# A change to a kernel

A Trainium2 kernel in Tile. Each change is traced through the code before it is run; then its result is given, and at the end why.

## The inputs

From the reference program:

~~~python
D_MODEL = 1024
BATCH = 1
SEQ = 2048
DEPTH = 2
HEAD_DIM = 64
N_Q_HEADS = 8
N_KV_HEADS = 2
Q_PER_KV = N_Q_HEADS // N_KV_HEADS
ATTN_WIDTH = N_Q_HEADS * HEAD_DIM
KV_WIDTH = N_KV_HEADS * HEAD_DIM
WINDOW = 128
ATTN_BLOCK = 128
ROPE_DIM = HEAD_DIM // 4
ROPE_THETA = 500000.0
N_SG_GROUPS = 8
SG_GROUP_DIM = 64
SG_WIDTH = N_SG_GROUPS * SG_GROUP_DIM
SG_CHUNK = 128
EVEN_GATE_WIDTH = ATTN_WIDTH + SG_WIDTH
EVEN_SPLITS = tuple(int(s) for s in np.cumsum([ATTN_WIDTH, KV_WIDTH, KV_WIDTH, SG_WIDTH, SG_WIDTH]))
EVEN_IN_WIDTH = EVEN_SPLITS[-1] + EVEN_GATE_WIDTH
RNN_WIDTH = D_MODEL
RNN_HEADS = 8
RNN_HEAD_DIM = RNN_WIDTH // RNN_HEADS
CONV_WIDTH = 4
CONV_PAD = (2, 1)
RG_LRU_C = 8.0
ODD_IN_WIDTH = 2 * RNN_WIDTH
N_EVEN = (DEPTH + 1) // 2
N_ODD = DEPTH // 2
DEEPNORM_ALPHA = (2 * DEPTH) ** 0.25
DEEPNORM_BETA = (8 * DEPTH) ** -0.25
LN_EPS = 1e-5
NEG_INF = -1e30
kernel_name = "hybrid_swa_gmlp_rglru_deepnorm_encoder"
_first_inputs = setup_inputs
~~~

The reference program's inputs, by name, type and shape:

~~~text
x: float32 [1, 2048, 1024]
c: float32 [1, 1024]
positions: int32 [1, 2048]
ada_w: float32 [2, 1024, 3072]
ada_b: float32 [2, 3072]
ln_g: float32 [2, 1024]
ln_b: float32 [2, 1024]
ev_w_in: float32 [1, 1024, 2816]
ev_w_out: float32 [1, 1024, 1024]
ev_sink: float32 [1, 8]
ev_sg_ln_g: float32 [1, 512]
ev_sg_ln_b: float32 [1, 512]
ev_sg_w: float32 [1, 8, 128, 128]
ev_sg_b: float32 [1, 8, 128]
od_w_in: float32 [1, 1024, 2048]
od_conv_w: float32 [1, 4, 1024]
od_conv_b: float32 [1, 1024]
od_w_a: float32 [1, 2, 8, 128, 128]
od_b_a: float32 [1, 2, 1024]
od_w_x: float32 [1, 2, 8, 128, 128]
od_b_x: float32 [1, 2, 1024]
od_lam: float32 [1, 2, 1024]
od_w_out: float32 [1, 1024, 1024]
~~~

## The kernel

This version passes the check below. Parts that the changes do not touch are left out, as marked.

~~~python
from contextlib import ExitStack
import concourse.bass as bass
import concourse.tile as tile
from concourse import mybir
from concourse._compat import with_exitstack
F32 = mybir.dt.float32
F32R = mybir.dt.float32r
I32 = mybir.dt.int32
AF = mybir.ActivationFunctionType
ALU = mybir.AluOpType
AX = mybir.AxisListType
PSUM = bass.MemoryType.PSUM
DRAM = bass.MemoryType.DRAM
S = 2048
D = 1024
KD = D // 128
C = 512
NT = S // C
ALPHA = 4.0 ** 0.25
EPS = 1e-5
BIG = 8e30
INV_FREQ = (1.0, 0.1939227432012558, 0.03760603070259094, 0.007292664609849453, 0.0014142135623842478,
            0.00027424818836152554, 5.3182957344688475e-05, 1.0313385246263351e-05)
PI = 3.14159265358979323846
PI_CLAMP = 3.1415925
BATCH = 2
NEL = 6
def two_pi_pieces(scale):
    from fractions import Fraction
    two_pi = Fraction("6.283185307179586476925286766559005768394338798750211641949889") * scale
    e = 0
    while Fraction(2) ** e <= two_pi:
        e += 1
    pieces = []
    rest = two_pi
    for _ in range(5):
        e -= 12
        n = int(rest / Fraction(2) ** e)
        pieces.append(float(n * Fraction(2) ** e))
        rest -= n * Fraction(2) ** e
    return pieces
@with_exitstack
def kernel_body(
    ctx: ExitStack,
    tc: tile.TileContext,
    x: bass.AP,
    c: bass.AP,
# ... lines 48 to 63 left out
    od_b_a: bass.AP,
    od_w_x: bass.AP,
    od_b_x: bass.AP,
    od_lam: bass.AP,
    od_w_out: bass.AP,
    out: bass.AP,
):
    nc = tc.nc
    act = nc.scalar.activation
    tt = nc.vector.tensor_tensor
    ts = nc.vector.tensor_scalar
    stt = nc.vector.scalar_tensor_tensor
    load = nc.sync.dma_start
    store = nc.sync.dma_start
    xs = x[0]
    left = nc.default_side
    right = "right" if left == "left" else "left"
    def pool(stack, name, side=None, bufs=1, space=None):
        kw = {} if space is None else {"space": space}
        if side is not None:
            kw["side"] = side
        return stack.enter_context(tc.tile_pool(name=name, bufs=bufs, reuse_waits="tile", **kw))
    const = pool(ctx, "const")
    dram = ctx.enter_context(tc.tile_pool(name="scratch", bufs=1, space=DRAM))
    h_d = []
    o_d = []
    for t in range(NT):
        h_d.append([])
        for i in range(2):
            hd = dram.tile([128, KD, C], F32, name=f"h_d{t}_{i}")
            h_d[t].append(hd)
        od = dram.tile([128, 4, C], F32, name=f"o_d{t}")
        o_d.append(od)
    x1_d = dram.tile([S, D], F32, name="x1_d")
    y_d = dram.tile([128, KD, S], F32, name="y_d")
    b_d = dram.tile([128, KD, S], F32, name="b_d")
    wo_d = []
    for i in range(16):
        wd = dram.tile([128, 2, C], F32, name=f"wo_d{i}")
        wo_d.append(wd)
    w_d = []
    for i in range(40):
        wd = dram.tile([128, 2, C], F32, name=f"w_d{i}")
        w_d.append(wd)
    ident = const.tile([128, 128], F32, name="ident")
    ident_r = const.tile([128, 128], F32R, name="ident_r")
    ones = const.tile([128, 128], F32, name="ones")
    nhalf = const.tile([128, 8], F32, name="nhalf")
    cond = const.tile([128, KD], F32, name="cond")
    vcol0 = const.tile([128, 56], F32, name="vcol0")
    vcol1 = const.tile([128, 88], F32, name="vcol1")
    shift = const.tile([128, 2, KD], F32, name="shift")
    scale = const.tile([128, 2, KD], F32, name="scale")
    psp = const.tile([128, 16], F32, name="psp")
    nsp = const.tile([128, 16], F32, name="nsp")
    hbx = const.tile([128, 16], F32, name="hbx")
    carry_f = const.tile([128, KD], F32, name="carry_f")
    halo_x = const.tile([128, KD, 4], F32, name="halo_x")
    halo_g = const.tile([128, KD, 2], F32, name="halo_g")
    first_h = const.tile([128, NT, KD], F32, name="first_h")
    first_a = const.tile([128, NT, KD], F32, name="first_a")
    def rsqrt_eps(dst, src, mul):
        n = dst.shape[-1]
        nc.gpsimd.tensor_scalar(out=dst, in0=src, scalar1=mul, scalar2=EPS, op0=ALU.mult, op1=ALU.add)
        nc.gpsimd.tensor_tensor(out=dst, in0=dst, in1=nhalf[:, 0:n], op=ALU.pow)
    def split(hi, lo, src):
        act(out=hi, in_=src, func=AF.Copy)
        tt(out=lo, in0=src, in1=hi.bitcast(F32), op=ALU.subtract)
    def mm3(ps, ahi, alo, bhi, blo, first, last):
        nc.tensor.matmul(ps, lhsT=ahi, rhs=bhi, start=first, stop=False)
        nc.tensor.matmul(ps, lhsT=ahi, rhs=blo, start=False, stop=False)
        nc.tensor.matmul(ps, lhsT=alo, rhs=bhi, start=False, stop=last)
    def bank(p, tag, shape=(128, C)):
        t = p.tile(list(shape), F32, tag=tag, name=tag)
        return t
    def modulation(mp, pp, tag, layer, part, n, gate=None):
        c0 = part * D + n * C
        acc = mp.tile([128, C], F32, tag="macc", bufs=2, name="macc")
        for k2 in range(KD // 2):
            aw = mp.tile([128, 2, C], F32, tag=tag, name="aw")
# ... lines 144 to 150 left out
        ps = bank(*pp)
        if part == 2:
            brow = mp.tile([1, C], F32, tag="brow", bufs=1, name="brow")
# ... lines 154 to 167 left out
    sa = ctx.enter_context(ExitStack())
    sb = ExitStack()
    ap = pool(sb, "attn", right)
    pj = pool(sb, "apj", bufs=2, space=PSUM)
# ... lines 172 to 177 left out
    posi = ap.tile([16, 128], I32, name="posi")
    load(out=posi, in_=positions.rearrange("o (b p) -> (o b) p", p=128))
    crow = ap.tile([8, 128], F32, name="crow")
# ... lines 181 to 185 left out
    vrow0 = ap.tile([56, 128], F32, name="vrow0")
# ... lines 187 to 189 left out
    nsink = ap.tile([128, 8], F32, name="nsink")
    nc.gpsimd.dma_start(out=nsink, in_=ev_sink.broadcast_to([128, 8]))
    ps = bank(px, "px")
    nc.tensor.transpose(ps[:, 0:8], crow, ident[0:8, 0:8])
    act(out=cond, in_=ps[:, 0:8], func=AF.Silu)
    class Ring:
        def __init__(self, p, tag, bufs):
            self.p, self.t, self.b = p, tag, bufs
        def tile(self, shape, dt, tag=None, bufs=None, name=None):
            if tag == "aw":
                tag, bufs = self.t, self.b
            r = self.p.tile(shape, dt, tag=tag, bufs=bufs, name=name)
            return r
    def modulation_rows(n):
        c0 = D + n * C
        ps = bank(pj, "pj")
        for k2 in range(KD // 2):
            aw = ap.tile([128, 2, C], F32, tag="P", bufs=4, name="awr")
# ... lines 208 to 211 left out
        row = ap.tile([1, C], F32, tag="qs", bufs=1, name="mrow")
        act(out=row, in_=ps[0:1, :], func=AF.Copy)
        ps = bank(psc, "psc")
# ... lines 215 to 218 left out
        stt(out=scale[:, 0, 4 * n:4 * n + 4], in0=ps[:, 0:4], scalar=1.0, in1=vcol0[:, v0:v0 + 4], op0=ALU.add,
            op1=ALU.add)
    cos_t = ap.tile([128, 16, 8], F32, name="cos_t")
    sin_t = ap.tile([128, 16, 8], F32, name="sin_t")
    mask = ap.tile([128, 384], F32, name="mask")
    posf = ap.tile([16, 128], F32, name="posf")
    nc.vector.tensor_copy(posf, posi)
    ps = bank(px, "px")
    nc.tensor.transpose(ps[:, 0:16], posf, ident[0:16, 0:16])
    ang = ap.tile([128, 16, 8], F32, name="ang")
    for i in range(8):
        ts(out=ang[:, :, i], in0=ps[:, 0:16], scalar1=INV_FREQ[i], scalar2=None, op0=ALU.mult)
    angl = ap.tile([128, 16, 8], F32, name="angl")
    turn = ap.tile([128, 16, 8], F32, name="turn")
    tmp = ap.tile([128, 16, 8], F32, name="tmp")
# ... lines 234 to 236 left out
        ts(out=turn, in0=ang, scalar1=1.0 / (2.0 * PI * lev), scalar2=magic, op0=ALU.mult, op1=ALU.add)
        ts(out=turn, in0=turn, scalar1=-magic, scalar2=None, op0=ALU.add)
# ... lines 239 to 241 left out
    tt(out=ang, in0=ang, in1=angl, op=ALU.add)
    ts(out=turn, in0=ang, scalar1=PI, scalar2=-2.0 * PI, op0=ALU.is_gt, op1=ALU.mult)
    ts(out=tmp, in0=ang, scalar1=-PI, scalar2=2.0 * PI, op0=ALU.is_lt, op1=ALU.mult)
    tt(out=ang, in0=ang, in1=turn, op=ALU.add)
    tt(out=ang, in0=ang, in1=tmp, op=ALU.add)
    ts(out=ang, in0=ang, scalar1=PI_CLAMP, scalar2=-PI_CLAMP, op0=ALU.min, op1=ALU.max)
    act(out=sin_t, in_=ang, func=AF.Sin)
    stt(out=turn, in0=ang, scalar=-1.0, in1=ang, op0=ALU.mult, op1=ALU.max)
    ts(out=turn, in0=turn, scalar1=-1.0, scalar2=PI / 2.0, op0=ALU.mult, op1=ALU.add)
    act(out=cos_t, in_=turn, func=AF.Sin)
    ps = bank(px, "px")
# ... lines 253 to 258 left out
    wqh = jp.tile([128, KD, 768], F32R, name="wqh")
    wql = jp.tile([128, KD, 768], F32R, name="wql")
    for k in range(KD):
        raw = jp.tile([128, 768], F32, tag="raw", bufs=2, name="raw")
        load(out=raw, in_=ev_w_in[0, k * 128:k * 128 + 128, 0:768])
        split(wqh[:, k], wql[:, k], raw)
    ts(out=nsink, in0=nsink, scalar1=-1.0, scalar2=None, op0=ALU.mult)
# ... lines 266 to 270 left out
    kT = ap.tile([128, 3, S], F32R, name="kT")
    vt = ap.tile([128, S // 128, 128], F32, name="vt")
    NB = S // 128
# ... lines 274 to 276 left out
    def build(u):
        t, uu = divmod(u, 2)
        hT = ([], [])
        for k2 in range(4):
            xp = jp.tile([128, 2, 256], F32, tag="xp", bufs=2, name="xp")
            load(out=xp, in_=xs[u * 256:u * 256 + 256, k2 * 256:k2 * 256 + 256].rearrange("(b p) f -> p b f", p=128))
            hi = jp.tile([128, 2, 256], F32R, tag="act", bufs=18, name="hhi")
            lo = jp.tile([128, 2, 256], F32R, tag="act", bufs=18, name="hlo")
# ... lines 285 to 288 left out
            h = jp.tile([128, 2, 256], F32, tag="hm", bufs=2, name="hm")
# ... lines 290 to 300 left out
    def project(blk):
        if blk >= NB:
            return
        hT = hTs[blk // 2]
        sl = slice(blk % 2 * 128, blk % 2 * 128 + 128)
# ... lines 306 to 312 left out
        qk = ap.tile([128, 10, 64], F32, tag="qk", bufs=4, name="qk")
# ... lines 314 to 317 left out
        rot = ap.tile([128, 4, 10, 8], F32, tag="rot", bufs=2, name="rot")
# ... lines 319 to 331 left out
        ks = ap.tile([128, 3, 128], F32R, tag="ks", bufs=2, name="ks")
# ... lines 333 to 335 left out
        tt(out=ks[:, 2, :].rearrange("p (k d) -> p k d", k=2), in0=kf, in1=kd[:, :, 0, :].bitcast(F32),
           op=ALU.subtract)
        ps = bank(px, "px")
# ... lines 339 to 342 left out
    def window(blk):
        lo_b = max(blk - 1, 0)
        return lo_b, min(blk + 2, NB) - lo_b
    def scores(blk):
# ... lines 347 to 349 left out
        W = nb * 128
# ... lines 351 to 353 left out
        qs = ap.tile([128, 8, 128], F32R, tag="qs", bufs=1, name="qs")
        qt = ap.tile([128, 8, 128], F32R, tag="qT", bufs=2, name="qT")
        nm = ap.tile([128, 8], F32, tag="nm", bufs=2, name="nm")
        rs = ap.tile([128, 8], F32, tag="rs", bufs=2, name="rs")
        es = ap.tile([128, 8], F32, tag="es", bufs=2, name="es")
        P = []
# ... lines 360 to 367 left out
        for kv in range(2):
            hs = slice(4 * kv, 4 * kv + 4)
            p = ap.tile([128, 4, 384], F32, tag="P", bufs=4, name="P")
# ... lines 371 to 391 left out
    def values(blk):
        lo_b, nb = window(blk)
        P = Pb.pop(blk)
        ops = bank(po, "po")
        for j in range(nb):
# ... lines 397 to 400 left out
            pt = ap.tile([128, 2, C], F32, tag="PT", bufs=2, name="PT")
            if j % 2 == 0:
                act(out=pt, in_=ps, func=AF.Copy)
            else:
                nc.vector.tensor_copy(pt, ps)
            for kv in range(2):
                nc.tensor.matmul(ops[64 * kv:64 * kv + 64, :], lhsT=vt[:, lo_b + j, 64 * kv:64 * kv + 64],
                                 rhs=pt[:, kv], start=(j == 0), stop=(j == nb - 1))
        t, b = divmod(blk, 4)
        o = ap.tile([128, 4, 128], F32, tag="oq", bufs=2, name="oq")
        act(out=o, in_=ops.rearrange("p (g n) -> p g n", g=4), func=AF.Copy)
        store(out=o_d[t][:, :, b * 128:b * 128 + 128], in_=o)
    build(0)
    project(0)
# ... lines 415 to 418 left out
    for blk in range(NB):
        scores(blk + 1)
        values(blk)
        project(blk + 3)
        if blk % 2 == 0 and blk + 4 < NB:
            build((blk + 4) // 2)
        if blk + 3 == NB - 1:
            spj.close()
    sb.close()
    cp = pool(sa, "work", left)
    pj = pool(sa, "pj", bufs=4, space=PSUM)
    pm = pool(sa, "pm", bufs=4, space=PSUM)
    def act_pair():
        hi = cp.tile([128, 2, C], F32R, tag="act", bufs=13, name="ahi")
        lo = cp.tile([128, 2, C], F32R, tag="act", bufs=13, name="alo")
        return hi, lo
    def wunit(srcs, perm=False):
        raw = cp.tile([128, C], F32, tag="raw", bufs=3, name="raw")
        for dst, src in srcs(raw):
            load(out=dst, in_=src)
        hl = cp.tile([128, 2, C], F32R, tag="hl", bufs=8, name="hl")
        if perm:
            v = [hl[:, i].rearrange("p (i u d) -> p i u d", u=2, i=4) for i in range(2)]
            split(v[0], v[1], raw.rearrange("p (u i d) -> p i u d", u=2, i=4))
        else:
            split(hl[:, 0], hl[:, 1], raw)
        return hl
    def banks():
        return [bank(pj, "pj") for _ in range(4)]
    def job_cm(unit, hT):
        ps = banks()
        for k in range(KD):
            hl = unit(k)
            for i in range(4):
                sl = slice(i * 128, i * 128 + 128)
                mm3(ps[i], hl[:, 0, sl], hl[:, 1, sl], hT[0][k], hT[1][k], k == 0, k == KD - 1)
        return ps
    def job_tm(unit, hT):
        ps = banks()
        for k in range(KD):
            hl = unit(k)
            for b in range(4):
                sl = slice(b * 128, b * 128 + 128)
                mm3(ps[b], hT[0][k][:, sl], hT[1][k][:, sl], hl[:, 0], hl[:, 1], k == 0, k == KD - 1)
        return ps
    def norm_rows(p, z, dst, g_bc, b_bc):
        st6 = p.tile([128, 2, 6], F32, tag="st6", bufs=2, name="st6")
        for n in range(2):
            nc.vector.bn_stats(st6[:, n, :], z[:, n * C:n * C + C])
        mv = p.tile([128, 2], F32, tag="mv", bufs=2, name="mv")
        nc.vector.bn_aggr(mv, st6.rearrange("p a b -> p (a b)"))
        rstd = p.tile([128, 1], F32, tag="rstd", bufs=2, name="rstd")
        rsqrt_eps(rstd, mv[:, 1:2], 1.0)
        stt(out=z, in0=z, scalar=mv[:, 0:1], in1=g_bc, op0=ALU.subtract, op1=ALU.mult)
        stt(out=z, in0=z, scalar=rstd, in1=b_bc, op0=ALU.mult, op1=ALU.add)
        store(out=dst, in_=z)
    sd = ExitStack()
    bp = pool(sd, "sgate", right)
    g_bc = bp.tile([128, D], F32, name="g_bc")
    b_bc = bp.tile([128, D], F32, name="b_bc")
    gate0 = bp.tile([128, D], F32, name="gate0")
    gate1 = bp.tile([128, D], F32, name="gate1")
    gates = (gate0, gate1)
    load(out=g_bc, in_=ln_g[0:1, :].broadcast_to([128, D]))
    load(out=b_bc, in_=ln_b[0:1, :].broadcast_to([128, D]))
    wsT = bp.tile([128, 8, 128], F32, name="wsT")
    bias_sg = bp.tile([128, 4, 128], F32, name="bias_sg")
    for g in range(2):
        wr = bp.tile([128, 4, 128], F32, tag="wsr", bufs=1, name="wsr")
        load(out=wr, in_=ev_sg_w[0, 4 * g:4 * g + 4].rearrange("g p q -> p g q"))
        ps = bank(pm, "pm")
        for i in range(4):
            nc.tensor.transpose(ps[:, i * 128:i * 128 + 128], wr[:, i, :], ident)
        act(out=wsT[:, 4 * g:4 * g + 4, :], in_=ps.rearrange("p (g n) -> p g n", g=4), func=AF.Copy)
    bs = ev_sg_b.rearrange("o (i u) p -> u o i p", u=2)
    for u in range(2):
        load(out=bias_sg[64 * u:64 * u + 64], in_=bs[u].broadcast_to([64, 4, 128]))
    ps = bank(pm, "pm")
    for u in range(2):
        nc.tensor.matmul(ps[64 * u:64 * u + 64, :], lhsT=ones[:, 0:64],
                         rhs=wsT.rearrange("p (i u) n -> p u i n", u=2)[:, u], start=True, stop=True)
    for i in range(4):
        stt(out=bias_sg[:, i, :], in0=ps[:, i * 128:i * 128 + 128], scalar=vcol0[:, 52 + i:53 + i],
            in1=bias_sg[:, i, :], op0=ALU.mult, op1=ALU.add)
    def cols(w, c0):
        return lambda k: (lambda raw: [(raw, w[k * 128:k * 128 + 128, c0:c0 + C])])
    def out_rows(w, c0):
        def f(k):
            if k < 4:
                return lambda raw: [(raw[64 * u:64 * u + 64], w[256 * u + 64 * k:256 * u + 64 * k + 64, c0:c0 + C])
                                    for u in range(2)]
            return lambda raw: [(raw, w[k * 128:k * 128 + 128, c0:c0 + C])]
        return f
    w0 = ev_w_in[0]
    w1 = ev_w_out[0]
    def load_hT(t):
        hT = ([], [])
        for k2 in range(4):
            hi, lo = act_pair()
            nc.gpsimd.dma_start(out=hi, in_=h_d[t][0][:, 2 * k2:2 * k2 + 2, :])
            nc.gpsimd.dma_start(out=lo, in_=h_d[t][1][:, 2 * k2:2 * k2 + 2, :])
            for j in range(2):
                hT[0].append(hi[:, j])
                hT[1].append(lo[:, j])
        return hT
    def put_y(y, slot, yt, yp):
        split(yp[0][:, slot % 2], yp[1][:, slot % 2], yt)
        y[0][slot] = yp[0][:, slot % 2]
        y[1][slot] = yp[1][:, slot % 2]
    def sgate(t, hT):
        cs = cols(w0, 1280)
        ps = job_tm(lambda k: wunit(cs(k)), hT)
        sv = []
        for b in range(4):
            pv = ps[b].rearrange("p (g d) -> p g d", g=8)
            mu = bp.tile([128, 8], F32, tag="mu", bufs=2, name="mu")
            nc.vector.tensor_reduce(out=mu, in_=pv, axis=AX.X, op=ALU.add)
            ts(out=mu, in0=mu, scalar1=-1.0 / 64.0, scalar2=None, op0=ALU.mult)
            v = bp.tile([128, 8, 64], F32, tag="sv", bufs=5, name="sv")
            sv.append(v)
            tt(out=v, in0=pv, in1=mu[:, :, None].to_broadcast([128, 8, 64]), op=ALU.add)
            sq = bp.tile([128, 8, 64], F32, tag="sq", bufs=2, name="sq")
            act(out=sq, in_=v, func=AF.Square)
            var = bp.tile([128, 8], F32, tag="var", bufs=2, name="var")
            nc.vector.tensor_reduce(out=var, in_=sq, axis=AX.X, op=ALU.add)
            rsqrt_eps(var, var, 1.0 / 64.0)
            tt(out=v, in0=v, in1=var[:, :, None].to_broadcast([128, 8, 64]), op=ALU.mult)
        gu = bp.tile([128, 4, C], F32, tag="gu", bufs=1, name="gu")
        cg = cols(w0, 2304)
        ps = job_cm(lambda k: wunit(cg(k)), hT)
        for i in range(4):
            act(out=gu[:, i], in_=ps[i], func=AF.Silu)
        cu = cols(w0, 768)
        ps = job_cm(lambda k: wunit(cu(k)), hT)
        for i in range(4):
            tt(out=gu[:, i], in0=ps[i], in1=gu[:, i], op=ALU.mult)
        y = ([None] * 8, [None] * 8)
        for i in range(4):
            ps = bank(pm, "pm")
            for b in range(4):
                for u in range(2):
                    nc.tensor.matmul(ps[64 * u:64 * u + 64, b * 128:b * 128 + 128], lhsT=sv[b][:, 2 * i + u, :],
                                     rhs=wsT[:, 2 * i + u, :], start=True, stop=True)
            yt = bp.tile([128, 4, 128], F32, tag="yt", bufs=2, name="yt")
            stt(out=yt, in0=ps.rearrange("p (b n) -> p b n", b=4), scalar=vcol0[:, 48 + i:49 + i],
                in1=bias_sg[:, i:i + 1, :].to_broadcast([128, 4, 128]), op0=ALU.mult, op1=ALU.add)
            yt = yt.rearrange("p b n -> p (b n)")
            tt(out=yt, in0=yt, in1=gu[:, i], op=ALU.mult)
            if i % 2 == 0:
                yp = act_pair()
            put_y(y, 4 + i, yt, yp)
        ca = cols(w0, 1792)
        ps = job_cm(lambda k: wunit(ca(k), perm=True), hT)
        for i in range(4):
            o = bp.tile([128, C], F32, tag="o", bufs=2, name="o")
            load(out=o, in_=o_d[t][:, i, :])
            yt = bp.tile([128, C], F32, tag="yt", bufs=2, name="yt2")
            act(out=yt, in_=ps[i], func=AF.Silu)
            tt(out=yt, in0=yt, in1=o, op=ALU.mult)
            if i % 2 == 0:
                yp = act_pair()
            put_y(y, i, yt, yp)
        return y
    def project_out(t, y):
        zt = []
        for b in range(4):
            z = bp.tile([128, D], F32, tag="z", bufs=5, name="z")
            load(out=z, in_=xs[t * C + b * 128:t * C + b * 128 + 128, :])
            zt.append(z)
        for n in range(2):
            cw = out_rows(w1, n * C)
            ps = job_tm(lambda k: wunit(cw(k)), y)
            for b in range(4):
                gz = bp.tile([128, C], F32, tag="gz", bufs=2, name="gz")
                tt(out=gz, in0=ps[b], in1=gate0[:, n * C:n * C + C], op=ALU.mult)
                zs = zt[b][:, n * C:n * C + C]
                stt(out=zs, in0=zs, scalar=ALPHA, in1=gz, op0=ALU.mult, op1=ALU.add)
        for b in range(4):
            r = t * C + b * 128
            norm_rows(bp, zt[b], x1_d[r:r + 128, :], g_bc, b_bc)
    def build1(t):
        hT = ([], [])
        for k2 in range(4):
            hi, lo = act_pair()
            for j in range(2):
                k = 2 * k2 + j
                xp = cp.tile([128, 4, 128], F32, tag="xp", bufs=2, name="xp")
                load(out=xp, in_=x1_d[t * C:t * C + C, k * 128:k * 128 + 128].rearrange("(b p) f -> p b f", p=128))
                ps = bank(pm, "pm")
                for b in range(4):
                    nc.tensor.transpose(ps[:, b * 128:b * 128 + 128], xp[:, b, :], ident)
                h = cp.tile([128, C], F32, tag="hm", bufs=2, name="hm")
                act(out=h, in_=ps, func=AF.Identity, scale=scale[:, 1, k:k + 1], bias=shift[:, 1, k:k + 1])
                split(hi[:, j], lo[:, j], h)
                hT[0].append(hi[:, j])
                hT[1].append(lo[:, j])
        return hT
    def prepare(i):
        raw = bp.tile([128, C], F32, tag="praw", bufs=2, name="praw")
        hl = bp.tile([128, 2, C], F32R, tag="phl", bufs=2, name="phl")
        if i < 16:
            n, k = divmod(i, KD)
            load(out=raw, in_=od_w_out[0, k * 128:k * 128 + 128, n * C:n * C + C])
            tt(out=raw, in0=raw, in1=gate1[:, n * C:n * C + C], op=ALU.mult)
            dst = wo_d[i]
        elif i < 48:
            n, k = divmod(i - 16, KD)
            load(out=raw, in_=od_w_in[0, k * 128:k * 128 + 128, n * C:n * C + C])
            dst = w_d[i - 16]
        else:
            g = i - 48
            v = raw.rearrange("p (e m n) -> p e m n", e=2, m=2)
            load(out=v[:, :, 0, :], in_=od_w_a[0, :, g].rearrange("e i j -> i e j"))
            load(out=v[:, :, 1, :], in_=od_w_x[0, :, g].rearrange("e i j -> i e j"))
            dst = w_d[i - 16]
        split(hl[:, 0], hl[:, 1], raw)
        store(out=dst, in_=hl.bitcast(F32))
    def vectors1():
        vrow1 = bp.tile([88, 128], F32, name="vrow1")
        load(out=vrow1[0:32], in_=od_conv_w.rearrange("o j (k p) -> (o j k) p", p=128))
        load(out=vrow1[32:40], in_=od_conv_b.rearrange("o (k p) -> (o k) p", p=128))
        load(out=vrow1[40:56], in_=od_b_a.rearrange("o e (k p) -> (o e k) p", p=128))
        load(out=vrow1[56:72], in_=od_b_x.rearrange("o e (k p) -> (o e k) p", p=128))
        load(out=vrow1[72:88], in_=od_lam.rearrange("o e (k p) -> (o e k) p", p=128))
        ps = bank(pm, "pm")
        nc.tensor.transpose(ps[:, 0:88], vrow1, ident[0:88, 0:88])
        act(out=vcol1, in_=ps[:, 0:88], func=AF.Copy)
        lam = vcol1[:, 72:88]
        la = bp.tile([128, 16], F32, name="la")
        lb = bp.tile([128, 16], F32, name="lb")
        ly = bp.tile([128, 16], F32, name="ly")
        l2 = bp.tile([128, 16], F32, name="l2")
        ts(out=la, in0=lam, scalar1=-1.0, scalar2=None, op0=ALU.mult)
        tt(out=lb, in0=la, in1=lam, op=ALU.min)
        nc.gpsimd.memset(ly, 2.718281828459045)
        nc.gpsimd.tensor_tensor(out=lb, in0=ly, in1=lb, op=ALU.pow)
        ts(out=ly, in0=lb, scalar1=2.0, scalar2=None, op0=ALU.add)
        nc.vector.reciprocal(ly, ly)
        tt(out=ly, in0=ly, in1=lb, op=ALU.mult)
        tt(out=l2, in0=ly, in1=ly, op=ALU.mult)
        ts(out=lb, in0=l2, scalar1=1.0 / 15.0, scalar2=1.0 / 13.0, op0=ALU.mult, op1=ALU.add)
        for d in (11, 9, 7, 5, 3, 1):
            tt(out=lb, in0=lb, in1=l2, op=ALU.mult)
            ts(out=lb, in0=lb, scalar1=1.0 / d, scalar2=None, op0=ALU.add)
        tt(out=lb, in0=lb, in1=ly, op=ALU.mult)
        ts(out=lb, in0=lb, scalar1=2.0, scalar2=None, op0=ALU.mult)
        stt(out=lb, in0=la, scalar=0.0, in1=lb, op0=ALU.max, op1=ALU.add)
        ts(out=psp, in0=lb, scalar1=8.0, scalar2=None, op0=ALU.mult)
        ts(out=nsp, in0=lb, scalar1=-8.0, scalar2=None, op0=ALU.mult)
        ts(out=hbx, in0=vcol1[:, 56:72], scalar1=0.5, scalar2=None, op0=ALU.mult)
    mods = {0: [(0, 2, 0), (0, 2, 1)], 1: [(1, 2, 0), (1, 2, 1), (1, 0, 0)], 2: [(1, 0, 1), (1, 1, 0), (1, 1, 1)]}
    prep = {0: range(16, 32), 1: range(32, 48), 2: list(range(48, 56)) + list(range(8)), 3: range(8, 16)}
    hT = load_hT(0)
    for t in range(NT):
        y = sgate(t, hT)
        for m in mods.get(t, []):
            modulation(Ring(bp, "aw", 2), (pm, "pm"), "aw", *m, gate=gates[m[0]])
        hT = load_hT(t + 1) if t + 1 < NT else build1(0)
        project_out(t, y)
        if t == 0:
            vectors1()
        for i in prep[t]:
            prepare(i)
    sd.close()
    se = ExitStack()
    rp = pool(se, "rnn", right)
    zero = rp.tile([128, 516], F32, name="zero")
    nc.gpsimd.memset(zero, 0.0)
    nc.gpsimd.memset(halo_x, 0.0)
    nc.gpsimd.memset(halo_g, 0.0)
    WM = 514
    def el(tag, bufs, dt=F32, w=WM):
        t = rp.tile([128, w], dt, tag=tag, bufs=bufs, name=tag)
        return t
    def after(ins, preds):
        for p in preds:
            tc.add_manual_dep(ins.ins, p.ins.name,
                              mybir.DependencyInfo(mybir.DependencyClass.NoSync, mybir.DependencyReason.DATA),
                              reason="table order")
    def unit1(i):
        hl = cp.tile([128, 2, C], F32R, tag="hl", bufs=8, name="hl")
        nc.gpsimd.dma_start(out=hl, in_=w_d[i])
        return hl
    def job1(hT, c0):
        return job_cm(lambda k: unit1(c0 // C * KD + k), hT)
    def span(t):
        j0 = 2 if t == 0 else 0
        return j0, (514 if t == NT - 1 else 512) - j0
    def x_job(t, hT, s):
        X = []
        for i, p in enumerate(job1(hT, s * C)):
            g = 4 * s + i
            xt = el("X", 5, w=520)
            act(out=xt[:, 4:516], in_=p, func=AF.Copy)
            nc.gpsimd.tensor_copy(xt[:, 0:4], halo_x[:, g, :])
            if t == NT - 1:
                nc.gpsimd.memset(xt[:, 516:518], 0.0)
            else:
                nc.gpsimd.tensor_copy(halo_x[:, g, :], xt[:, 512:516])
            X.append(xt)
        return X
    def g_job(t, hT, s):
        G = []
        for i, p in enumerate(job1(hT, D + s * C)):
            g = 4 * s + i
            sg = el("sg", 2, w=C)
            act(out=sg, in_=p, func=AF.Tanh, scale=0.5)
            gt = el("G", 5)
            stt(out=gt[:, 2:514], in0=sg, scalar=1.0, in1=p, op0=ALU.add, op1=ALU.mult)
            nc.gpsimd.tensor_copy(gt[:, 0:2], halo_g[:, g, :])
            if t < NT - 1:
                nc.gpsimd.tensor_copy(halo_g[:, g, :], gt[:, 512:514])
            G.append(gt)
        return G
    state = {"last": []}
    def front(t, s, X):
        j0, W = span(t)
        w = slice(j0, j0 + W)
        pieces = [(j0, W)] if W <= C else [(0, 256), (256, W - 256)]
        res = []
        for g0 in range(0, 4, BATCH):
            sig, tab, root = [], [], []
            ra, T, ii = {}, {}, {}
            for i in range(g0, g0 + BATCH):
                g = 4 * s + i
                xt = X[i]
                xc = el("xc", 4)
                ts(out=xc[:, w], in0=xt[:, w], scalar1=vcol1[:, g:g + 1], scalar2=vcol1[:, 32 + g:33 + g],
                   op0=ALU.mult, op1=ALU.add)
                for j in range(1, 4):
                    stt(out=xc[:, w], in0=xt[:, j0 + j:j0 + j + W], scalar=vcol1[:, 8 * j + g:8 * j + g + 1],
                        in1=xc[:, w], op0=ALU.mult, op1=ALU.add)
                xhi = el("xhi", 2, F32R)
                xlo = el("xlo", 2, F32R)
                split(xhi[:, w], xlo[:, w], xc[:, w])
                hl = unit1(32 + g)
                for e in range(2):
                    q = 8 * e + g
                    ra[i, e] = el("ra", NEL)
                    T[i, e] = el("T", NEL)
                    ii[i, e] = el("ii", NEL)
                    for m in range(2):
                        for p0, n in pieces:
                            p = bank(pm, "pm")
                            sl = slice((2 * e + m) * 128, (2 * e + m) * 128 + 128)
                            mm3(p[:, 0:n], hl[:, 0, sl], hl[:, 1, sl], xhi[:, p0:p0 + n], xlo[:, p0:p0 + n], True,
                                True)
                            if m == 0:
                                r = act(out=ra[i, e][:, p0:p0 + n], in_=p[:, 0:n], func=AF.Sigmoid,
                                        bias=vcol1[:, 40 + q:41 + q])
                                after(r, state["last"])
                                sig.append(r)
                            else:
                                r = act(out=ii[i, e][:, p0:p0 + n], in_=p[:, 0:n], func=AF.Tanh, scale=0.5,
                                        bias=hbx[:, q:q + 1])
                                after(r, state["last"])
                                tab.append(r)
                    r = act(out=T[i, e][:, w], in_=ra[i, e][:, w], func=AF.Tanh, scale=psp[:, q:q + 1])
                    tab.append(r)
                    stt(out=ii[i, e][:, w], in0=ii[i, e][:, w], scalar=1.0, in1=xc[:, w], op0=ALU.add, op1=ALU.mult)
            for i in range(g0, g0 + BATCH):
                for e in range(2):
                    q = 8 * e + 4 * s + i
                    r = act(out=ra[i, e][:, w], in_=ra[i, e][:, w], func=AF.Exp, scale=nsp[:, q:q + 1])
                    after(r, sig)
                    tab.append(r)
                    a2 = el("a2", 2)
                    tt(out=a2[:, w], in0=ra[i, e][:, w], in1=ra[i, e][:, w], op=ALU.mult)
                    stt(out=T[i, e][:, w], in0=a2[:, w], scalar=1.0, in1=T[i, e][:, w], op0=ALU.add, op1=ALU.mult)
            for i in range(g0, g0 + BATCH):
                g = 4 * s + i
                for e in range(2):
                    t_, a_, b_ = T[i, e][:, w], ra[i, e][:, w], ii[i, e][:, w]
                    r = act(out=t_, in_=t_, func=AF.Sqrt, scale=0.25)
                    after(r, tab)
                    root.append(r)
                    tt(out=b_, in0=b_, in1=t_, op=ALU.mult)
                    if e == 0:
                        nc.vector.tensor_tensor_scan(out=t_, data0=a_, data1=b_,
                                                     initial=0.0 if t == 0 else carry_f[:, g:g + 1], op0=ALU.mult,
                                                     op1=ALU.add)
                        nc.gpsimd.tensor_copy(carry_f[:, g:g + 1], T[i, 0][:, j0 + W - 1:j0 + W])
                    else:
                        nc.vector.tensor_tensor_scan(out=t_[:, ::-1], data0=a_[:, ::-1], data1=b_[:, ::-1],
                                                     initial=0.0, op0=ALU.mult, op1=ALU.add)
                        nc.gpsimd.tensor_copy(first_h[:, t, g:g + 1], T[i, 1][:, j0:j0 + 1])
                        if t < NT - 1:
                            nc.vector.tensor_tensor_scan(out=b_[:, ::-1], data0=a_[:, ::-1],
                                                         data1=zero[:, w][:, ::-1], initial=1.0, op0=ALU.mult,
                                                         op1=ALU.add)
                            nc.gpsimd.tensor_copy(first_a[:, t, g:g + 1], ii[i, 1][:, j0:j0 + 1])
                tt(out=T[i, 0][:, w], in0=T[i, 0][:, w], in1=T[i, 1][:, w], op=ALU.add)
                res.append((T[i, 0], ii[i, 1]))
            state["last"] = root
        return res
    y3 = ([], [])
    def back(t, s, res, G):
        j0, W = span(t)
        w = slice(j0, j0 + W)
        tok = slice(t * C - 2 + j0, t * C - 2 + j0 + W)
        for i in range(4):
            g = 4 * s + i
            y, A = res[i]
            stt(out=y[:, w], in0=y[:, w], scalar=0.5, in1=G[i][:, w], op0=ALU.mult, op1=ALU.mult)
            if t == NT - 1:
                store(out=y_d[:, g, t * C - 2:t * C], in_=y[:, 0:2])
                if i % 2 == 0:
                    yp = act_pair()
                split(yp[0][:, i % 2], yp[1][:, i % 2], y[:, 2:514])
                y3[0].append(yp[0][:, i % 2])
                y3[1].append(yp[1][:, i % 2])
            else:
                store(out=y_d[:, g, tok], in_=y[:, w])
                stt(out=A[:, w], in0=A[:, w], scalar=0.5, in1=G[i][:, w], op0=ALU.mult, op1=ALU.mult)
                store(out=b_d[:, g, tok], in_=A[:, w])
    for t in range(NT):
        if t < NT - 1:
            for s in range(2):
                X = x_job(t, hT, s)
                if s == 1:
                    nxt = build1(t + 1)
                f = front(t, s, X)
                back(t, s, f, g_job(t, hT, s))
            hT = nxt
        else:
            X = x_job(t, hT, 0)
            f0 = front(t, 0, X)
            X = x_job(t, hT, 1)
            f1 = front(t, 1, X)
            back(t, 0, f0, g_job(t, hT, 0))
            back(t, 1, f1, g_job(t, hT, 1))
    se.close()
    op = pool(ctx, "outp", right)
    g_bc = op.tile([128, D], F32, name="g_bc1")
    b_bc = op.tile([128, D], F32, name="b_bc1")
# ... lines 854 to 856 left out
    for k in range(KD):
        w = op.tile([128, 2, 2, C], F32R, name=f"wo{k}")
        wo.append(w)
    cr = op.tile([128, NT, KD], F32, name="cr")
    for t in range(NT - 2, -1, -1):
        if t == NT - 2:
            nc.vector.tensor_copy(cr[:, t], first_h[:, t + 1])
        else:
            tt(out=cr[:, t], in0=first_a[:, t + 1], in1=cr[:, t + 1], op=ALU.mult)
            tt(out=cr[:, t], in0=cr[:, t], in1=first_h[:, t + 1], op=ALU.add)
    def load_y(t):
        if t == NT - 1:
            return y3
        y = ([], [])
        for k2 in range(4):
            yt = op.tile([128, 2, C], F32, tag="yt", bufs=2, name="yt")
            load(out=yt, in_=y_d[:, 2 * k2:2 * k2 + 2, t * C:t * C + C])
            bt = op.tile([128, 2, C], F32, tag="bt", bufs=2, name="bt")
            n = C if t < NT - 2 else C - 2
            load(out=bt[:, :, 0:n], in_=b_d[:, 2 * k2:2 * k2 + 2, t * C:t * C + n])
            for j in range(2):
                k = 2 * k2 + j
                for u, c0, c1 in ((t, 0, C - 2), (t + 1, C - 2, C)):
                    if u < NT - 1:
                        stt(out=yt[:, j, c0:c1], in0=bt[:, j, c0:c1], scalar=cr[:, u, k:k + 1],
                            in1=yt[:, j, c0:c1], op0=ALU.mult, op1=ALU.add)
            hi, lo = act_pair()
            split(hi, lo, yt)
# ... lines 885 to 888 left out
    def finish(t, b, z):
        r = t * C + b * 128
        norm_rows(op, z, out[0, r:r + 128, :], g_bc, b_bc)
    def residual_tile(t, b):
        r = t * C + b * 128
        z = op.tile([128, D], F32, tag="z", bufs=4, name="z")
        load(out=z, in_=x1_d[r:r + 128, :])
        return z
    def unit_out(i):
        hl = cp.tile([128, 2, C], F32R, tag="hl", bufs=8, name="hl")
        nc.gpsimd.dma_start(out=hl, in_=wo_d[i])
        return hl
    def resident(n, k):
        nc.gpsimd.dma_start(out=wo[k][:, n], in_=wo_d[n * KD + k])
        return wo[k][:, n]
    zt = [residual_tile(NT - 1, b) for b in range(4)]
    for n in range(2):
        cs = slice(n * C, n * C + C)
        ps = job_tm(unit_out if n == 0 else lambda k: resident(1, k), y3)
        for b in range(4):
            stt(out=zt[b][:, cs], in0=zt[b][:, cs], scalar=ALPHA, in1=ps[b], op0=ALU.mult, op1=ALU.add)
    for b in range(4):
        finish(NT - 1, b, zt[b])
    for k in range(KD):
        resident(0, k)
    for t in range(NT - 2, -1, -1):
        y = load_y(t)
        for b in range(4):
            z = residual_tile(t, b)
            sl = slice(b * 128, b * 128 + 128)
            for n in range(2):
                ps = bank(pj, "pj")
                cs = slice(n * C, n * C + C)
                for k in range(KD):
                    mm3(ps, y[0][k][:, sl], y[1][k][:, sl], wo[k][:, n, 0], wo[k][:, n, 1], k == 0, k == KD - 1)
                stt(out=z[:, cs], in0=z[:, cs], scalar=ALPHA, in1=ps, op0=ALU.mult, op1=ALU.add)
            finish(t, b, z)
_INS = ["x", "c", "positions", "ada_w", "ada_b", "ln_g", "ln_b", "ev_w_in", "ev_w_out", "ev_sink", "ev_sg_ln_g",
        "ev_sg_ln_b", "ev_sg_w", "ev_sg_b", "od_w_in", "od_conv_w", "od_conv_b", "od_w_a", "od_b_a", "od_w_x",
        "od_b_x", "od_lam", "od_w_out"]
_OUTS = [((1, 2048, 1024), "float32")]
def kernel(**inputs):
    import numpy as _np
    import concourse.bacc as _bacc
    import concourse.tile as _tile
    from concourse import mybir as _mybir
    from concourse.bass_utils import run_bass_kernel_spmd as _run
    nc = _bacc.Bacc("TRN2", target_bir_lowering=False, num_devices=1)
    arrays, args = {}, []
    for name in _INS:
        a = _np.ascontiguousarray(inputs[name])
        arrays[f"in_{name}_dram"] = a
        args.append(nc.dram_tensor(f"in_{name}_dram", a.shape, _mybir.dt.from_np(a.dtype), kind="ExternalInput").ap())
    for i, (shape, dtype) in enumerate(_OUTS):
        dt = _mybir.dt.from_np(_np.dtype(dtype))
        args.append(nc.dram_tensor(f"out_{i}_dram", shape, dt, kind="ExternalOutput").ap())
    with _tile.TileContext(nc) as tc:
        kernel_body(tc, *args)
    r = _run(nc, [arrays], core_ids=[0])
    got = tuple(r.results[0][f"out_{i}_dram"] for i in range(len(_OUTS)))
    return got[0]
~~~

## The check

Each version is built for the chip and then run in the instruction-level simulator with its race detector on. The run must end, and the outputs must be finite and agree with the reference within bounds. A version can fail by a data race, a semaphore race, a deadlock, NaN or inf, wrong values, a read of memory that it has not written, or a refusal by the build. The simulator fills memory that was never written with NaN and refuses most reads of bytes that still belong to an earlier tile. Tile gives a tile its slot at its first write; tiles of one tag take their slots in the order in which the code first writes them, while other ready work may be reordered; a deadlock over slots is found when the kernel is built.

## Change 1, to the kernel above

~~~diff
--- before.py
+++ after.py
@@ -24,7 +24,7 @@
 PI = 3.14159265358979323846
 PI_CLAMP = 3.1415925
 BATCH = 2
-NEL = 6
+NEL = 9
 def two_pi_pieces(scale):
     from fractions import Fraction
     two_pi = Fraction("6.283185307179586476925286766559005768394338798750211641949889") * scale
@@ -67,6 +67,8 @@
     od_lam: bass.AP,
     od_w_out: bass.AP,
     out: bass.AP,
+    upto=9,
+    dbg=None,
 ):
     nc = tc.nc
     act = nc.scalar.activation
@@ -425,9 +427,14 @@
         if blk + 3 == NB - 1:
             spj.close()
     sb.close()
+    if dbg is not None and upto == 1:
+        for t in range(NT):
+            store(out=dbg['o'][t], in_=o_d[t])
+        return
     cp = pool(sa, "work", left)
-    pj = pool(sa, "pj", bufs=4, space=PSUM)
-    pm = pool(sa, "pm", bufs=4, space=PSUM)
+    sp = ExitStack()
+    pj = pool(sp, "pj", bufs=6, space=PSUM)
+    pm = pool(sp, "pm", bufs=2, space=PSUM)
     def act_pair():
         hi = cp.tile([128, 2, C], F32R, tag="act", bufs=13, name="ahi")
         lo = cp.tile([128, 2, C], F32R, tag="act", bufs=13, name="alo")
@@ -453,13 +460,13 @@
                 sl = slice(i * 128, i * 128 + 128)
                 mm3(ps[i], hl[:, 0, sl], hl[:, 1, sl], hT[0][k], hT[1][k], k == 0, k == KD - 1)
         return ps
-    def job_tm(unit, hT):
+    def job_tm(unit, hT, order=range(KD)):
         ps = banks()
-        for k in range(KD):
+        for i, k in enumerate(order):
             hl = unit(k)
             for b in range(4):
                 sl = slice(b * 128, b * 128 + 128)
-                mm3(ps[b], hT[0][k][:, sl], hT[1][k][:, sl], hl[:, 0], hl[:, 1], k == 0, k == KD - 1)
+                mm3(ps[b], hT[0][k][:, sl], hT[1][k][:, sl], hl[:, 0], hl[:, 1], i == 0, i == KD - 1)
         return ps
     def norm_rows(p, z, dst, g_bc, b_bc):
         st6 = p.tile([128, 2, 6], F32, tag="st6", bufs=2, name="st6")
@@ -532,11 +539,13 @@
         for b in range(4):
             pv = ps[b].rearrange("p (g d) -> p g d", g=8)
             mu = bp.tile([128, 8], F32, tag="mu", bufs=2, name="mu")
-            nc.vector.tensor_reduce(out=mu, in_=pv, axis=AX.X, op=ALU.add)
-            ts(out=mu, in0=mu, scalar1=-1.0 / 64.0, scalar2=None, op0=ALU.mult)
+            with tc.high_priority():
+                nc.vector.tensor_reduce(out=mu, in_=pv, axis=AX.X, op=ALU.add)
+                ts(out=mu, in0=mu, scalar1=-1.0 / 64.0, scalar2=None, op0=ALU.mult)
             v = bp.tile([128, 8, 64], F32, tag="sv", bufs=5, name="sv")
             sv.append(v)
-            tt(out=v, in0=pv, in1=mu[:, :, None].to_broadcast([128, 8, 64]), op=ALU.add)
+            with tc.high_priority():
+                tt(out=v, in0=pv, in1=mu[:, :, None].to_broadcast([128, 8, 64]), op=ALU.add)
             sq = bp.tile([128, 8, 64], F32, tag="sq", bufs=2, name="sq")
             act(out=sq, in_=v, func=AF.Square)
             var = bp.tile([128, 8], F32, tag="var", bufs=2, name="var")
@@ -547,11 +556,13 @@
         cg = cols(w0, 2304)
         ps = job_cm(lambda k: wunit(cg(k)), hT)
         for i in range(4):
-            act(out=gu[:, i], in_=ps[i], func=AF.Silu)
+            with tc.high_priority():
+                act(out=gu[:, i], in_=ps[i], func=AF.Silu)
         cu = cols(w0, 768)
         ps = job_cm(lambda k: wunit(cu(k)), hT)
         for i in range(4):
-            tt(out=gu[:, i], in0=ps[i], in1=gu[:, i], op=ALU.mult)
+            with tc.high_priority():
+                tt(out=gu[:, i], in0=ps[i], in1=gu[:, i], op=ALU.mult)
         y = ([None] * 8, [None] * 8)
         for i in range(4):
             ps = bank(pm, "pm")
@@ -573,7 +584,8 @@
             o = bp.tile([128, C], F32, tag="o", bufs=2, name="o")
             load(out=o, in_=o_d[t][:, i, :])
             yt = bp.tile([128, C], F32, tag="yt", bufs=2, name="yt2")
-            act(out=yt, in_=ps[i], func=AF.Silu)
+            with tc.high_priority():
+                act(out=yt, in_=ps[i], func=AF.Silu)
             tt(out=yt, in0=yt, in1=o, op=ALU.mult)
             if i % 2 == 0:
                 yp = act_pair()
@@ -587,10 +599,11 @@
             zt.append(z)
         for n in range(2):
             cw = out_rows(w1, n * C)
-            ps = job_tm(lambda k: wunit(cw(k)), y)
+            ps = job_tm(lambda k: wunit(cw(k)), y, (4, 5, 6, 7, 0, 1, 2, 3))
             for b in range(4):
                 gz = bp.tile([128, C], F32, tag="gz", bufs=2, name="gz")
-                tt(out=gz, in0=ps[b], in1=gate0[:, n * C:n * C + C], op=ALU.mult)
+                with tc.high_priority():
+                    tt(out=gz, in0=ps[b], in1=gate0[:, n * C:n * C + C], op=ALU.mult)
                 zs = zt[b][:, n * C:n * C + C]
                 stt(out=zs, in0=zs, scalar=ALPHA, in1=gz, op0=ALU.mult, op1=ALU.add)
         for b in range(4):
@@ -679,7 +692,13 @@
             vectors1()
         for i in prep[t]:
             prepare(i)
+    if dbg is not None and upto == 2:
+        store(out=dbg['x1'], in_=x1_d)
+        return
     sd.close()
+    sp.close()
+    pj = pool(sa, "pj1", bufs=5, space=PSUM)
+    pm = pool(sa, "pm1", bufs=3, space=PSUM)
     se = ExitStack()
     rp = pool(se, "rnn", right)
     zero = rp.tile([128, 516], F32, name="zero")
@@ -709,7 +728,8 @@
         for i, p in enumerate(job1(hT, s * C)):
             g = 4 * s + i
             xt = el("X", 5, w=520)
-            act(out=xt[:, 4:516], in_=p, func=AF.Copy)
+            with tc.high_priority():
+                act(out=xt[:, 4:516], in_=p, func=AF.Copy)
             nc.gpsimd.tensor_copy(xt[:, 0:4], halo_x[:, g, :])
             if t == NT - 1:
                 nc.gpsimd.memset(xt[:, 516:518], 0.0)
@@ -717,27 +737,33 @@
                 nc.gpsimd.tensor_copy(halo_x[:, g, :], xt[:, 512:516])
             X.append(xt)
         return X
+    state = {"last": [], "pend": []}
     def g_job(t, hT, s):
         G = []
         for i, p in enumerate(job1(hT, D + s * C)):
             g = 4 * s + i
+            gt = el("G", 5)
+            with tc.high_priority():
+                act(out=gt[:, 2:514], in_=p, func=AF.Copy)
             sg = el("sg", 2, w=C)
-            act(out=sg, in_=p, func=AF.Tanh, scale=0.5)
-            gt = el("G", 5)
-            stt(out=gt[:, 2:514], in0=sg, scalar=1.0, in1=p, op0=ALU.add, op1=ALU.mult)
+            r = act(out=sg, in_=gt[:, 2:514], func=AF.Tanh, scale=0.5)
+            if t < NT - 1:
+                after(r, state["last"])
+                state["pend"].append(r)
+            stt(out=gt[:, 2:514], in0=sg, scalar=1.0, in1=gt[:, 2:514], op0=ALU.add, op1=ALU.mult)
             nc.gpsimd.tensor_copy(gt[:, 0:2], halo_g[:, g, :])
             if t < NT - 1:
                 nc.gpsimd.tensor_copy(halo_g[:, g, :], gt[:, 512:514])
             G.append(gt)
         return G
-    state = {"last": []}
     def front(t, s, X):
         j0, W = span(t)
         w = slice(j0, j0 + W)
         pieces = [(j0, W)] if W <= C else [(0, 256), (256, W - 256)]
         res = []
         for g0 in range(0, 4, BATCH):
-            sig, tab, root = [], [], []
+            sig, tab, root = [], state["pend"], []
+            state["pend"] = []
             ra, T, ii = {}, {}, {}
             for i in range(g0, g0 + BATCH):
                 g = 4 * s + i
@@ -797,11 +823,13 @@
                         nc.vector.tensor_tensor_scan(out=t_, data0=a_, data1=b_,
                                                      initial=0.0 if t == 0 else carry_f[:, g:g + 1], op0=ALU.mult,
                                                      op1=ALU.add)
-                        nc.gpsimd.tensor_copy(carry_f[:, g:g + 1], T[i, 0][:, j0 + W - 1:j0 + W])
+                        if t < NT - 1:
+                            nc.gpsimd.tensor_copy(carry_f[:, g:g + 1], T[i, 0][:, j0 + W - 1:j0 + W])
                     else:
                         nc.vector.tensor_tensor_scan(out=t_[:, ::-1], data0=a_[:, ::-1], data1=b_[:, ::-1],
                                                      initial=0.0, op0=ALU.mult, op1=ALU.add)
-                        nc.gpsimd.tensor_copy(first_h[:, t, g:g + 1], T[i, 1][:, j0:j0 + 1])
+                        eng = nc.gpsimd if t < NT - 1 else nc.vector
+                        eng.tensor_copy(first_h[:, t, g:g + 1], T[i, 1][:, j0:j0 + 1])
                         if t < NT - 1:
                             nc.vector.tensor_tensor_scan(out=b_[:, ::-1], data0=a_[:, ::-1],
                                                          data1=zero[:, w][:, ::-1], initial=1.0, op0=ALU.mult,
@@ -841,10 +869,10 @@
                 back(t, s, f, g_job(t, hT, s))
             hT = nxt
         else:
-            X = x_job(t, hT, 0)
-            f0 = front(t, 0, X)
-            X = x_job(t, hT, 1)
-            f1 = front(t, 1, X)
+            X0 = x_job(t, hT, 0)
+            X1 = x_job(t, hT, 1)
+            f0 = front(t, 0, X0)
+            f1 = front(t, 1, X1)
             back(t, 0, f0, g_job(t, hT, 0))
             back(t, 1, f1, g_job(t, hT, 1))
     se.close()
@@ -942,7 +970,7 @@
     for i, (shape, dtype) in enumerate(_OUTS):
         dt = _mybir.dt.from_np(_np.dtype(dtype))
         args.append(nc.dram_tensor(f"out_{i}_dram", shape, dt, kind="ExternalOutput").ap())
-    with _tile.TileContext(nc) as tc:
+    with _tile.TileContext(nc, schedule_with_timeline_sim=True) as tc:
         kernel_body(tc, *args)
     r = _run(nc, [arrays], core_ids=[0])
     got = tuple(r.results[0][f"out_{i}_dram"] for i in range(len(_OUTS)))
~~~

### Trace

1. Hunks in order.
   - `NEL = 9`: tags `ra`, `T`, `ii` of pool "rnn" go from 6 to 9 slots.
   - `upto`, `dbg` and two early returns are added.
   - PSUM pools `pj` 6 + `pm` 2 go on a new stack `sp`.
   - `job_tm` gains `order`; flags use `i`.
   - `high_priority` goes round PSUM evacuations in `sgate`, `project_out`, `x_job`, `g_job`.
   - `project_out` uses order (4..7, 0..3).
   - `sp.close()`, then pools `pj1` 5 + `pm1` 3.
   - `g_job` copies the bank into `gt`, with Tanh and `stt` reading `gt`; ordering edges go through `state["last"]` and `state["pend"]`.
   - For the last `t` the `carry_f` copy is dropped and the `first_h` copy moves to VectorE.
   - For the last `t` both `x_job` calls precede both `front` calls.
   - `schedule_with_timeline_sim=True`.

2. Space for `NEL`. A tile of 514 fp32 is 2056 B, taken as 2080 padded. Pool "rnn": G 5, xc 4, xhi 2, xlo 2, ra/T/ii 27, a2 2 = 42 × 2080 = 87360; X 10400; sg 4096; zero 2080; total 103936. Pool "work": act 53248, raw 6144, hl 32768, xp 4096, hm 4096 = 100352. Const adds about 2976. The sum is 207264 B. The Trainium skill's SBUF page gives about 208 KiB usable, 212992 B. A cross-check: in the sgate phase the passing code has 100352 + 2976 + roughly 107600 (four 4096 rows, z 20480, sv 10240, gu, phl and aw 8192 each, and so on) = about 210900. The new phase is smaller than one that already fits. Closed.

3. The early returns. `kernel_body(tc, *args)` passes no `dbg`, so it stays None and both tests are false. The new names collide with no positional argument.

4. PSUM pools. 6 + 2 = 8 banks, then 5 + 3 = 8; each tile is 512 fp32, one 2 KiB bank. `sd.close()` and `sp.close()` come before the new pools are entered on `sa`. `bank(pj, "pj")` and `bank(pm, "pm")` read the enclosing variables at call time, so `job_cm`, `build1`, `front` and the closing loop see `pj1`, `pm1`. The last call on the old pools is in the `t = 3` pass (`build1(0)`, `project_out(3)`); their readers are recorded accessors, so Tile's waits cover the bank reuse. Closed.

5. Are 2 `pm` banks enough in sgate? `build1`: one bank, four transposes, one ACT read. The y loop: one bank, one `stt`. `vectors1` and the `wsT` setup: one at a time. None of these printed uses needs a second bank before the first is read. `modulation` is partly left out; its remaining bank use is not guessed at.

6. `pj` 6: `banks()` takes 4. The next job's third bank waits on the first evacuations, which need only `mu`/`sv`, `gu`, `yt`, `gz`. `yt` is mixed: `yt` written by a normal-priority `stt`, `yt2` by a high-priority Silu, 2 slots. Could `yt2` take a slot ahead of an earlier `yt`? Tiles of one tag are first written in code order, so no. Its blocker, an earlier `yt`, is freed by `put_y`, whose `act` slots are 8 for hT + 4 for slots 4 to 7 = 12 ≤ 13. The priority blocks alter no operand.

7. Reordered contraction. `order = (4,5,6,7,0,1,2,3)`: trip `i=0` is `k=4`, `start=True`; trip `i=7` is `k=3`, `stop=True`. `unit(k)` and `hT[..][k]` use the same `k`, and `out_rows` keeps its `k < 4` branch. On the PSUM page of the Trainium skill the first matmul of a group must clear the bits; here `ahi·bhi` of `i=0` does, once per bank. The final stage's calls use the default range. All eight y slots are filled by `put_y` before the call. Values differ only in summation order.

8. `g_job` values. Old: (tanh(p/2)+1)·p. New: `gt` = p by ACT Copy, `sg` = tanh(0.5·gt), `gt` = (sg+1)·gt, in place at one address per element. Columns 2:514 are 512 wide, matching the bank. Columns 0:2 come from `halo_g`; the halo copy of 512:514 follows the `stt` as a tracked read. All operands are SBUF fp32 except the Copy's PSUM source, legal for ScalarE.

9. Do the edges form a cycle? For t=0, s=0: `front` sets `last` to the batch-1 roots; four Tanhs come after them and enter `pend`. The next `front` takes `pend` into `tab` of batch 0, so its Sqrts follow those Tanhs. Every edge points forward in code. Middle, t=1, s=1: same. At t=3, `f0` takes the four Tanhs of `g_job(2,1)`; later `g_job` calls add none. Those Tanhs need G slots (5), freed by `back(2,0)`, and two `sg` slots, all earlier work. `pend` is cleared after being taken. No cycle.

10. Last `t`, X with 5 slots. X0 takes 4 tiles, X1[0] the fifth; X1[1..3] need X0[0..2] released. Those are read only by the `ts` and three `stt` of `front(3,0)`, which comes later in code. Does anything hold that back behind X1? The convolution needs an `xc` slot: 4 slots, last used by `front(2,1)`, whose `hl`, `pm`, `ra`, `T`, `ii` first writes all precede X1. Its three tiles need no `hl` and no `pj`. X1's 8 `hl` tiles need only its four `pj` banks, free once X0 is copied out, and matmuls do not wait for X1's evacuation. So X0[0..2] are read, released, and X1[1..3] get slots. Front's own `hl` tiles follow X1's and are freed by its matmuls.

11. `T` at t=3: f0 leaves 4 held, f1 batch 0 brings 8, batch 1 wants 10 by its fourth tile against 9. The tenth waits for `back(3,0)`. That needs `g_job(3,0)`: 8 `hl` tiles, queued after f1's four. The matmuls of f1 need `ra` and `ii`, whose batch-0 slots release after the scans (`A` is unread at t=3), with 9 slots each. The f1 `hl` tiles are therefore freed, `pj1` has 5 banks, and `back(3,0)` frees four `T`. No deadlock.

12. `first_h[:, 3]` is now written on VectorE from `T[i,1]` after the scan and before the `tt` sum, a [128,1] copy. Reads in the `cr` loop are tracked. A same-engine read after write needs a semaphore on the Trainium skill's VectorE page; Tile emits it. `carry_f` at t=3 has no later reader: the scan uses it only at its own t, from t=2's copy.

13. Forecast: no fault found. The riskiest new access is X1[1] taking X0[0]'s slot before `front(3,0)` appears in code; it closes because `ts(out=xc[:, w], in0=xt[:, w], ...)` and the three `stt` after it depend on nothing of X1. Residual doubt sits in the unprinted part of `modulation` with 2 banks and in the scheduling flag. A pass is expected.

Verdict before the run: it passes the check (chance of passing: 84 in 100).

### Result

The version passed the check.

## Why change 1 passed

A near version deadlocked:

~~~text
DeadlockException: Deadlock detected!
Tile G_13764 (needed by I-13769, InstTensorCopy from kernel.py::743) is waiting for a slot of tag 'G' (without tag= or offset=, a tile's tag is its name) of pool 'rnn' (bufs=5); all of that tag's slots are held by G_13598, G_13604, G_13610, G_13616, G_13758.
Tile T_13399 (needed by I-13421, InstActivation from kernel.py::791) is waiting for a slot of tag 'T' (without tag= or offset=, a tile's tag is its name) of pool 'rnn' (bufs=8); all of that tag's slots are held by T_12738, T_12799, T_12894, T_12955, T_13182, T_13243, T_13338, T_13363.
[cut]
~~~

From that version to this one (the hunks that bear on the fault; 10 others are left out):

~~~diff
--- before.py
+++ after.py
@@ -25,5 +25,5 @@
 PI_CLAMP = 3.1415925
 BATCH = 2
-NEL = 8
+NEL = 9
 def two_pi_pieces(scale):
     from fractions import Fraction
@@ -738,6 +748,7 @@
             sg = el("sg", 2, w=C)
             r = act(out=sg, in_=gt[:, 2:514], func=AF.Tanh, scale=0.5)
-            after(r, state["last"])
-            state["pend"].append(r)
+            if t < NT - 1:
+                after(r, state["last"])
+                state["pend"].append(r)
             stt(out=gt[:, 2:514], in0=sg, scalar=1.0, in1=gt[:, 2:514], op0=ALU.add, op1=ALU.mult)
             nc.gpsimd.tensor_copy(gt[:, 0:2], halo_g[:, g, :])
~~~

The tightest place is tag `T` at t=3. `f0` leaves its four `T[i, 0]` held for `back(t, 0, ...)`; `f1` batch 0 leaves two, and batch 1 wants four: ten against `NEL = 9`. Batch 1 frees none early, since its Sqrts wait for `tab`, which includes every Tanh into `T`. So the tenth tile must wait for `back(3,0)`, hence for the Tanhs of `g_job(3,0)`.

Because both fronts precede that call, `state["last"]` then holds the batch-1 roots of `f1`. The line `if t < NT - 1:` around `after(r, state["last"])` keeps those Tanhs off them.

The near version had the edge unconditionally and 8 slots. Its message fits: `T_13399` is the ninth tile, and the eight holders match 4 + 2 + 2. Four of the `G` holders are likely those of `g_job(3,0)`, whose `back` could not run, and `G_13758` the first of `g_job(3,1)`. Roots waited for `T`, `T` for `back`, `back` for Tanh, Tanh for roots.

By count, nine slots with the edge would still lack a tenth (not run). The earlier passing kernel, with 6 slots, had no edge on that Tanh. The rule fits the message and the code: a slot frees only after its tile's last access.

On a chip. No chip run of this version is shown, and a pass in the simulator leaves that open.

The trace in hindsight. The forecast was right. Step 11 decided it: "batch 1 wants 10 by its fourth tile against 9", released through `back(3,0)`. It does not name the guard that lets `g_job(3,0)` run before the roots of `f1`; step 9 supplies only that at t=3 "later `g_job` calls add none". Step 13 ranked the `X1` slots as riskiest instead, a place the near run's printed message does not touch. Step 5 left `modulation` open and step 13 the scheduling flag; the pass settles both for the build and the simulator.

To carry over. When ordering edges are added to a kernel with limited tile slots, take every loop trip whose call order differs (here the last) and check that no instruction which must run to free a slot is ordered behind one that needs that slot.
